# A change to a kernel

A Trainium2 kernel in raw Bass. Each change is traced through the code before it is run; then its result is given, and at the end why.

## The inputs

From the reference program:

~~~python
D_MODEL = 1024
BATCH = 1
SEQ = 256
DEPTH = 2
GRID_W = 64
CTX_LEN = 256
HEAD_DIM = 64
BLK = 128
WINDOW = 128
ROPE_THETA = 10000.0
EPS = 1e-6
NEG = -1e30
N_HEADS_A = 8
N_KV_A = 2
GROUP_A = N_HEADS_A // N_KV_A
N_HEADS_B = 8
N_KV_B = 2
GROUP_B = N_HEADS_B // N_KV_B
QA_W = N_HEADS_A * HEAD_DIM
KVA_W = N_KV_A * HEAD_DIM
QB_W = N_HEADS_B * HEAD_DIM
KVB_W = N_KV_B * HEAD_DIM
IN_AB = QA_W + 2 * KVA_W + QB_W + 2 * KVB_W
AB_SPLITS = (QA_W, QA_W + KVA_W, QA_W + 2 * KVA_W, QA_W + 2 * KVA_W + QB_W, QA_W + 2 * KVA_W + QB_W + KVB_W)
MIX_AB = QA_W + QB_W
N_HEADS_C = 8
DV_C = 2 * HEAD_DIM
IN_C = 3 * N_HEADS_C * DV_C
MIX_C = N_HEADS_C * DV_C
N_GROUPS = 4
EXPERTS_PER_GROUP = 8
N_EXPERTS = N_GROUPS * EXPERTS_PER_GROUP
TOP_K = 2
D_EXPERT = 512
N_EVEN = (DEPTH + 1) // 2
N_ODD = DEPTH // 2
NSA_HEADS = 8
NSA_KV_GROUPS = 2
NSA_HEAD_DIM = 64
NSA_BRANCHES = 3
CMP_BLOCK = 32
CMP_STRIDE = 16
CMP_HIDDEN = 256
SEL_BLOCK = 64
N_SELECT = 16
N_LOCAL = 2
MLA_HEADS = 8
def setup_inputs(seed=0):
    out = dict(first_inputs(seed))
    for name, value in second_inputs(seed + 1).items():
        if name != "x":
            out[name + "_2"] = value
    return out
def setup_inputs(seed=0):
    import zlib
    import numpy as np
    out = dict(_drawn_inputs(seed))
    spreads = {}
    factors = {'norm_mix': 3.235,
     'qn_a': 8.0,
     'kn_a': 8.0,
     'sink_a': 8.0,
     'qn_b': 8.0,
     'kn_b': 8.0,
     'qn_c': 6.568,
     'kn_c': 6.87,
     'lam_c': 2.722,
     'b_group': 5.61,
     'b_expert': 8.0,
     'cmp_pos_k_2': 7.8,
     'mla_q_norm_2': 8.0,
     'mla_kv_norm_2': 3.194,
     'nsa_out_norm_2': 4.353,
     'mla_out_norm_2': 4.192,
     'mlp_norm_2': 2.843}
    for name, (base, spread) in spreads.items():
        noise = np.random.default_rng([zlib.crc32(name.encode()), seed]).standard_normal(out[name].shape)
        drawn = base * np.exp(spread * noise) if base else spread * noise
        out[name] = __import__('jax').numpy.asarray(drawn.astype(out[name].dtype))
    for name, factor in factors.items():
        out[name] = (out[name] * factor).astype(out[name].dtype)
    return out
~~~

## The kernel

This version passes the check below. Parts that the changes do not touch are left out, as marked.

~~~python
from contextlib import ExitStack, contextmanager
import numpy as np
import concourse.bass as bass
from concourse import mybir
P = 128
D = 1024
KB = D // P
DEPTH = 2
SEQ = 256
CTX = 256
TOK = SEQ + CTX
HD = 64
NEG = -1e30
EPS = 1e-6
GROUPS, PER_GROUP, EXPERTS = 4, 8, 32
ROUTES = GROUPS + EXPERTS
SLOTS = 64
PAIRS = EXPERTS // 2
DFF = 4096
MOD_BLOCKS = 6 * D // 512
SCALE = HD ** -0.5
MLA_D = 96
MLA_SCALE = MLA_D ** -0.5
LAM_INIT = 0.8 - 0.6 * float(np.exp(-0.3))
IN2 = 1720
# ... lines 26 to 39 stand in the diff
    ("ident", 128), ("cos_ax", 128), ("sin_ax", 128), ("cos_a", 128), ("sin_a", 128), ("cos_b", 64), ("sin_b", 64),
    ("window", 512), ("causal", 128), ("cmp_add", 32), ("cmp_keep", 32), ("before", 128), ("ones", 128),
    ("slot", P), ("rank_e", EXPERTS), ("rank_g", GROUPS), ("fold", 2), ("block_diag", 8),
# ... lines 43 to 49 left out
def constants():
    c = {}
    part = np.arange(P)
    c["ident"] = np.eye(P)
# ... lines 54 to 56 left out
    half = HD // 2
# ... lines 58 to 61 left out
    for name, dim in (("a", HD), ("b", 32)):
# ... lines 63 to 80 left out
class Slots:
    def __init__(self):
        self.places, self.at, self.count, self.user = EARLY_PLACES, 0, 0, {}
    def resize(self, size):
        self.places, self.at = list(range(size)), 0
    def take(self):
        slot = self.places[self.at % len(self.places)]
        before = self.user.get(slot)
        self.user[slot] = self.count
# ... lines 90 to 92 left out
class Tally:
    def __init__(self, sem, unit=1):
        self.sem, self.unit, self.n, self.laps = sem, unit, 0, []
# ... lines 96 to 107 left out
def laps(eng, trips, per):
    with eng.Fori(0, trips) as i:
# ... lines 110 to 113 left out
        for t, m in per.items():
            assert t.n - start[t] == m, (t.sem, t.n - start[t], m)
# ... lines 116 to 118 left out
def build(nc, t):
# ... lines 120 to 124 left out
    with ctx:
        def sb(name, shape, dt=f32):
            return ctx.enter_context(nc.sbuf_tensor(name, shape, dt))
        def sem(name):
            return ctx.enter_context(nc.semaphore(name))
        par, con = sb("par", [P, par_w]), sb("con", [P, con_w])
# ... lines 131 to 133 left out
        gate = sb("gate", [P, 2, 2, D])
        rows = sb("rows", [P, 4, D])
        arena = sb("arena", [P, 18432])
        psum = ctx.enter_context(nc.psum_tensor("psum", [P, 8, 512], f32))
        def pa(name, at=0, width=None):
            o, w = par_at[name]
            return par[:, o + at:o + at + (width or w - at)]
        def co(name, at=0, width=None):
            o, w = con_at[name]
            return con[:, o + at:o + at + (width or w - at)]
        ident = co("ident")
# ... lines 145 to 154 left out
        gain8 = sb("gain8", [P, 6, HD])
        nsink = sb("nsink", [P, 8])
        lam = sb("lam", [P, 8])
# ... lines 158 to 216 left out
        spare = gate[:, :, :, :].rearrange("p a b n -> p (a b n)")
# ... lines 218 to 228 left out
        half_sums = [x.rearrange("p a n -> p (a n)").rearrange("p (s n) -> p s n", s=4)
                     for x in (rows[:, 0:2, :], rows[:, 2:4, :], hT[:, 0:4, :], hT[:, 4:8, :])]
        PRODUCTS = dict(p1=0, p2=1, p3=2, p5=3, p7=4, p6=5, p4=7)
# ... lines 232 to 237 stand in the diff
        whole_at[14] = hT[:, :, :].rearrange("p a n -> p (a n)")
        def slot_at(i):
            if i < RING:
# ... lines 241 to 243 left out
            if i < 10:
                return gate[:, i - 8, :, :].rearrange("p a n -> p (a n)")
            if i < 12:
# ... lines 247 to 252 stand in the diff
        mm_v, v_free = sem("mm_v"), sem("v_free")
        mm_a, a_free = sem("mm_a"), sem("a_free")
        v_step, a_step, p_step = sem("v_step"), sem("a_step"), sem("p_step")
        c_ready, mod_row = sem("c_ready"), sem("mod_row")
        x_tile = sem("x_tile")
        x_ready, ss_ready, rs_done, xn_ready, gain_ready = (sem(n) for n in ("x_ready", "ss_ready", "rs_done", "xn_ready", "gain_ready"))
        hs_ready, hs_done, rows_ready = sem("hs_ready"), sem("hs_done"), sem("rows_ready")
        att_s, att_m, att_e, att_t, att_tv, att_ta, att_pv, att_o = (
            sem(n) for n in ("att_s", "att_m", "att_e", "att_t", "att_tv", "att_ta", "att_pv", "att_o"))
        ab_scored, ab_biased, ab_exp, ab_inverse, ab_spread, ab_copied, ab_turned, ab_tv, ab_ta, ab_pv, ab_out = (
            sem("ab_" + n) for n in ("scored", "biased", "exp", "inverse", "spread", "copied", "turned", "tv", "ta", "pv", "out"))
        c_scored, c_biased, c_exp, c_mixed, c_turned, c_ta, c_pv, c_out = (
            sem("c_" + n) for n in ("scored", "biased", "exp", "mixed", "turned", "ta", "pv", "out"))
        routed, exp_ready, chosen, pick_ready, sil_ready = (
            sem(n) for n in ("routed", "exp_ready", "chosen", "pick_ready", "sil_ready"))
        final_in, c_in = sem("final_in"), sem("c_in")
# ... lines 269 to 275 stand in the diff
        half_in, half_ready, half_used, relu_done, sums_ready = (sem(n) for n in ("half_in", "half_ready", "half_used", "relu_done", "sums_ready"))
        o_turned, o_taken, mix_ready, mix_done = (sem(n) for n in ("o_turned", "o_taken", "mix_ready", "mix_done"))
        rounds_ready = sem("rounds_ready")
        late = [{n: sem(f"late_{n}{l}") for n in ("loaded", "free", "product", "v", "a", "step", "round", "added")} for l in range(2)]
        def row(src, off, n):
            return src[off:off + n]
# ... lines 282 to 307 left out
        def groups_2():
            out = []
            for m in (0, 1):
# ... lines 311 to 315 left out
                out.append(dict(nk=16, heads=parted, mask=(0, co("cmp_add", at=16 * m, width=16)), sink=None, dv=HD, scale=SCALE,
                                scores=[(q[h], half(kC, h)[:, h // 4, :]) for h in parted], pv_all=vBD, parted=True,
                                gate=(m, 0), keep=co("cmp_keep", at=16 * m, width=1), out=oA[:, m, 0:512], first=True))
                for kind in ("sel", "win", "mla"):
                    w = 0 if kind == "sel" else 1
                    for h0 in range(0, 8, 1024 // nk):
                        hs = list(range(h0, h0 + 1024 // nk))[:8]
                        g = dict(nk=nk, heads=hs, mask=(P * m, co("causal")), sink=None, dv=HD)
# ... lines 324 to 326 left out
                        if kind == "mla":
                            g.update(scale=MLA_SCALE, out=oA[:, m, 512 + HD * h0:512 + HD * (hs[-1] + 1)],
                                     scores=[(qM[0:MLA_D, h, P * m:P * m + P], kM[0:MLA_D, h, 0:nk]) for h in hs],
                                     pv=[[VM[:, b, HD * h:HD * h + HD] for b in range(m + 1)] for h in hs])
                        else:
                            v0 = VW2 if w else VS2
                            g.update(scale=SCALE, out=oA[:, m, HD * h0:HD * (h0 + len(hs))], gate=(m, 1 + w), first=False,
                                     scores=[(q[h], half(kSD, h)[:, w, h // 4, 0:nk]) for h in hs],
                                     pv=[[PR[:, b, v0 + HD * (h // 4):v0 + HD * (h // 4) + HD] for b in range(m + 1)] for h in hs])
                        out.append(g)
            return out
        AB = [dict(norm=[(0, 8, 0)], v=None, q=(0, 4, 0), k=None),
              dict(norm=[(0, 2, 1), (4, 4, 2)], v=(128, 128, 0), q=(256, 2, 4), k=(0, 0)),
              dict(norm=[(0, 4, 2), (4, 2, 3)], v=(384, 128, 128), q=(0, 2, 6), k=(256, 2))]
# ... lines 341 to 347 left out
        def flat(bank):
            return psum[:, bank:bank + 2, :].rearrange("p a n -> p (a n)")
# ... lines 350 to 356 stand in the diff
            ss, hs, step = Tally(ss_ready), Tally(hs_ready), Tally(p_step)
            step.n = 1
# ... lines 359 to 406 left out
            def dispatch():
                pool.wait_ge(x_zeroed, 16)
                pool.wait_ge(hrow_ready, 1)
# ... lines 410 to 415 left out
            rsqrt_heads(12, HD)
# ... lines 417 to 423 left out
            rsqrt_heads(2 * 2 + 2 * 4, HD)
# ... lines 425 to 438 left out
                rsqrt(rstd[:, 0, m:m + 1], sumsq[:, 0, m:m + 1], D).then_inc(rs_done, 1)
        @block.scalar
# ... lines 441 to 447 stand in the diff
            job = [0]
            own = {}
            def so_far(sem):
                return own.setdefault(sem.name, Tally(sem)).next()
# ... lines 452 to 455 left out
            def squares(tiles):
                for m, tile in enumerate(tiles):
# ... lines 458 to 496 left out
            def norm(n, which, tiles):
                act.wait_ge(gain_ready, n + 1)
                for r in (1, 0)[2 - len(tiles) // 2:]:
                    cols = slice(SEQ * (len(tiles) // 2 - 1 - r), SEQ * (len(tiles) // 2 - r))
                    for k in (2, 6):
                        act.wait_ge(mm_a, jobs.next())
                        bank = next_bank()
                        for j in range(2):
                            inst = act.activation(hT[:, k + j, cols], bank[:, SEQ * j:SEQ * j + SEQ], ACT.Identity,
                                                  bias=modT[n // 2][:, 24 * which + k + j, r:r + 1], scale=gain[:, which, k + j, r:r + 1])
                        inst.then_inc(a_free, 1)
                        act.wait_ge(a_free, so_far(a_free))
# ... lines 509 to 523 left out
            def project2(l):
# ... lines 525 to 535 left out
                def up_T(dst, m):
                    for j in range(2):
                        act.wait_ge(mm_a, jobs.next())
                        bank = next_bank()
                        act.activation(dst[0:MLA_D, 4 * j:4 * j + 4, P * m:P * m + P],
# ... lines 541 to 544 left out
                def compressed_T(m):
                    act.wait_ge(mm_a, jobs.next())
                    src = next_bank().rearrange("p (b n o) -> p b n o", b=4, o=2)
                    dst = kvT2[:, :, 64 * m:64 * m + 64]
                    act.activation(dst[0:64], src[0:64, :, :, 0], ACT.Copy)
                    act.activation(dst[64:128], src[64:128, :, :, 1], ACT.Copy).then_inc(a_free, 1)
                    act.activation(mark[:, 1:2], par[:, 0:1], ACT.Copy).then_inc(kv_turned, 1)
# ... lines 552 to 573 left out
            def mlp():
                for c in range(8):
# ... lines 576 to 582 left out
                    act.activation(mark[:, 1:2], par[:, 0:1], ACT.Copy).then_inc(relu_done, 1)
# ... lines 584 to 610 left out
            def attention(groups):
                def exps(g):
# ... lines 613 to 615 left out
                    if g["sink"] is not None:
# ... lines 617 to 624 left out
                for n in range(len(groups)):
# ... lines 626 to 629 left out
                    else:
                        act.activation(mark[:, 1:2], par[:, 0:1], ACT.Copy).then_inc(att_ta, 1)
# ... lines 632 to 667 left out
            def attention_c():
# ... lines 669 to 679 left out
                act.activation(exp_table[:, :], ident[:, 0:1], ACT.Exp)
# ... lines 681 to 690 left out
            def lam_exp():
                act.wait_ge(routed, routing.next())
                act.activation(lam[:, 2:4], lam[:, 0:2], ACT.Exp).then_inc(exp_ready, 1)
# ... lines 694 to 701 left out
            def moe(l):
# ... lines 703 to 707 left out
                if l:
                    squares([2, 3])
                    norm(3, 1, [2, 3])
# ... lines 711 to 732 left out
                act.activation(mark[:, 1:2], par[:, 0:1], ACT.Copy).then_inc(hrow_ready, 1)
# ... lines 734 to 753 left out
                with laps(act, PAIRS // 2 - 1, {jobs: 6, chunks: 12, own[sil_ready.name]: 2, own[a_free.name]: 6}):
# ... lines 755 to 761 left out
                with act.If(count > 0):
                    with laps(act, nt, {product: 5 * EXPERTS, mine: 3 * EXPERTS}):
                        with laps(act, EXPERTS, {product: 5, mine: 3}):
# ... lines 765 to 770 left out
                            act.wait_ge(s["product"], product.next(2))
                            act.activation(yLate[:, 0:512], psum[:, 7, :], ACT.Copy).then_inc(s["a"], 1)
                            act.wait_ge(s["a"], so_far(s["a"]))
# ... lines 774 to 781 stand in the diff
            store_gates(1)
            chunks.n += 4
            moe(0)
# ... lines 785 to 806 left out
        def _(dve):
# ... lines 808 to 813 left out
            def so_far(sem):
                return own.setdefault(sem.name, Tally(sem)).next()
# ... lines 816 to 818 left out
            def gains2():
                for name, at, n in (("attn_norm", G_ATTN, D), ("q_norm", G_Q, 256), ("kv_norm", G_KV, 256),
                                    ("mix_norm", G_MIX, 512), ("mlp_norm", G_MLP, D)):
                    w = par_at[name][1]
                    inst = dve.tensor_scalar(g2[:, at:at + w], pa(name), n ** 0.5, None, ALU.mult)
# ... lines 824 to 831 stand in the diff
                dve.tensor_scalar(nsink[:, :], pa("sink"), -1.0, None, ALU.mult)
                dve.tensor_scalar(slot_base[:, :], co("rank_e"), -float(SLOTS), float(SLOTS * EXPERTS), ALU.mult, ALU.add)
                dve.tensor_tensor(LP[:, 0:P], ident, co("slot"), ALU.mult).then_inc(v_step, 1)
                dve.wait_ge(v_step, so_far(v_step))
                dve.tensor_reduce(spill[:, :], LP[:, 0:P], AX, ALU.add).then_inc(v_step, 1)
                dve.wait_ge(v_step, so_far(v_step))
                dve.tensor_scalar(spill[:, :], spill[:, :], float(SLOTS * EXPERTS), None, ALU.add)
                dve.tensor_scalar(sub8[:, :], pa("subln"), (1 - LAM_INIT) * 128 ** 0.5, None, ALU.mult).then_inc(v_step, 1)
                dve.wait_ge(v_step, so_far(v_step))
            def mod_gains(l, w):
                g = pa(("norm_mix", "norm_ffn")[w], at=KB * l, width=KB)[:, :, None].to_broadcast([P, KB, 2])
# ... lines 843 to 854 left out
            def with_bias(l, c, bank):
                bias = pa("b_mod", at=6 * KB * l, width=6 * KB)[:, 4 * c:4 * c + 4, None].to_broadcast([P, 4, 2])
# ... lines 857 to 880 left out
            def norm(n, which, tiles):
                dve.wait_ge(gain_ready, n + 1)
                for r in (1, 0)[2 - len(tiles) // 2:]:
                    cols = slice(SEQ * (len(tiles) // 2 - 1 - r), SEQ * (len(tiles) // 2 - r))
                    for k in (0, 4):
                        dve.wait_ge(mm_v, jobs.next())
                        bank = next_bank()
                        for j in range(2):
                            inst = dve.tensor_scalar(hT[:, k + j, cols], bank[:, SEQ * j:SEQ * j + SEQ], gain[:, which, k + j, r:r + 1],
                                                     modT[n // 2][:, 24 * which + k + j, r:r + 1], ALU.mult, ALU.add)
                        inst.then_inc(v_free, 1)
                        dve.wait_ge(v_free, so_far(v_free))
# ... lines 893 to 906 left out
            def h64(ap, n=HD):
                return ap.rearrange("p (h n) -> p h n", n=n)
            def rope(dst, src, heads, n, cos, sin):
                m = n // 2
                s, a, b = h64(src, n), h64(TA[:, 0:heads * n], n), h64(TB[:, 0:heads * n], n)
# ... lines 912 to 915 left out
                return dve.tensor_tensor(h64(dst, n), a, b, ALU.add)
            def head_norm(bank, gains, keep=None, n=HD):
# ... lines 918 to 932 left out
                for h0, nh, g in gains:
                    x = h64(TX)[:, h0:h0 + nh, :]
                    inst = dve.tensor_tensor(x, x, gain8[:, g:g + 1, :].to_broadcast([P, nh, HD]), ALU.mult)
                inst.then_inc(v_step, 1)
                dve.wait_ge(v_step, so_far(v_step))
            def heads_ab():
                for j in range(12):
# ... lines 940 to 954 left out
                    head_norm(bank, b["norm"], keep)
                    r = R[j % 2]
                    if tile >= 2:
                        tab = slice(HD * (tile - 2), HD * (tile - 2) + HD)
                        inst = rope(r, TX, 8, HD, co("cos_ax")[:, tab], co("sin_ax")[:, tab])
                    else:
                        inst = dve.tensor_copy(r, TX)
                    if b["k"]:
# ... lines 963 to 965 left out
                        inst = dve.tensor_copy(KDUP[j % 2].rearrange("p (g s n) -> p g s n", g=2, s=2),
                                               h64(r[:, k0:k0 + P])[:, :, None, :].to_broadcast([P, 2, 2, HD]))
# ... lines 968 to 978 left out
            def heads_c():
                j = 0
                scaled_half(0)
                for c in range(6):
                    if c == 1:
                        turned_half(1, 0, 0)
                    tiles = (2, 3) if c < 2 else (0, 1, 2, 3)
                    for tile in tiles:
# ... lines 987 to 996 left out
                        if tile >= 2:
                            tab = slice(HD * (tile - 2), HD * (tile - 2) + HD)
                            inst = rope(R[j % 2], TX, 8, HD, co("cos_ax")[:, tab], co("sin_ax")[:, tab])
# ... lines 1000 to 1004 left out
            def attention(l, groups):
                def maxima(g):
# ... lines 1007 to 1028 left out
                    if g["sink"] is None:
                        dve.tensor_scalar(nbias[:, b, 0:heads], mx[:, b, 0:heads], -g["scale"], None, ALU.mult).then_inc(att_m, 1)
                        dve.wait_ge(att_m, so_far(att_m))
                    else:
                        h = g["sink"]
# ... lines 1034 to 1042 left out
                def output(g):
# ... lines 1044 to 1047 left out
                    if g["sink"] is not None:
# ... lines 1049 to 1057 left out
                    if "gate" in g:
                        m, branch = g["gate"]
# ... lines 1060 to 1063 left out
                    if "gate" in g and not g["first"]:
# ... lines 1065 to 1089 left out
            def attention_ab():
                def maxima(n):
# ... lines 1092 to 1106 left out
                    sink = nsink[:, g["head"]:g["head"] + heads].rearrange("p (t s) -> p s t", s=2)
                    top, bias = (x[:, b, 0:heads].rearrange("p (s t) -> p s t", s=2) for x in (mx, nbias))
                    dve.tensor_tensor(bias, top, sink, ALU.min).then_inc(v_step, 1)
                    dve.wait_ge(v_step, so_far(v_step))
                    dve.tensor_tensor(top, bias, sink, ALU.subtract).then_inc(ab_biased, 1)
# ... lines 1112 to 1147 left out
            def attention_c():
# ... lines 1149 to 1152 left out
                def inverse(n):
# ... lines 1154 to 1157 left out
                    dve.scalar_tensor_tensor(rden[:, b, 2:3], rden[:, b, 1:2], lam[:, 7:8], psums[:, b, 0:1], ALU.mult, ALU.mult).then_inc(v_step, 1)
# ... lines 1159 to 1173 left out
            def differential():
                lp = pa("lam").rearrange("p (a n) -> p a n", a=4)
                dve.tensor_tensor(LP[:, 0:128].rearrange("p (a n) -> p a n", a=2), lp[:, 0:4:2, :], lp[:, 1:4:2, :], ALU.mult).then_inc(v_step, 1)
# ... lines 1177 to 1182 stand in the diff
                dve.tensor_scalar(lam[:, 6:7], lam[:, 4:5], LAM_INIT, None, ALU.add).then_inc(v_step, 1)
                dve.wait_ge(v_step, so_far(v_step))
                dve.tensor_scalar(lam[:, 7:8], lam[:, 6:7], -1.0, None, ALU.mult).then_inc(v_step, 1)
                dve.wait_ge(v_step, so_far(v_step))
# ... lines 1187 to 1199 left out
            def outputs_T(nt, blocks):
                for k in blocks:
                    dve.wait_ge(mm_v, jobs.next())
                    bank = next_bank()
# ... lines 1204 to 1210 stand in the diff
                        mod_rows(11, 4, 1)
                        mod_columns(1, 11, 1)
                        take_gates(1, 0)
                        take_gates(1, 1)
                    for tile in tiles:
# ... lines 1216 to 1220 left out
                        dve.tensor_tensor(TMP, bank, gate[:, which, 1 if tile < 2 else 0, cols], ALU.mult).then_inc(v_free, 1)
                        dve.wait_ge(v_free, so_far(v_free))
                        done = x_tile if c else v_step
                        dve.tensor_tensor(X[:, tile, cols], X[:, tile, cols], TMP, ALU.add).then_inc(done, 1)
                        dve.wait_ge(done, so_far(done))
                        if c and len(tiles) == 4 and tile:
# ... lines 1227 to 1232 left out
            def choose(l, nt):
# ... lines 1234 to 1237 left out
                def one_hot(dst, src, best, rank, w, scratch):
                    dve.tensor_tensor(scratch, src, over(best, w), ALU.is_equal).then_inc(v_step, 1)
# ... lines 1240 to 1244 left out
                    dve.tensor_tensor(dst, scratch, over(tab(2, 1, 8), w), ALU.is_equal).then_inc(v_step, 1)
# ... lines 1246 to 1308 left out
            def late_rows(l, nt, count):
# ... lines 1310 to 1315 left out
                with dve.If(count > 0):
# ... lines 1317 to 1349 left out
                    for tile in range(nt):
                        f, x = facc[:, tile, :], X[:, tile + 2 * l, :]
                        dve.tensor_tensor(f, f, expert_gate(l, tile), ALU.mult).then_inc(s["round"], 1)
                        dve.wait_ge(s["round"], so_far(s["round"]))
                        dve.tensor_tensor(x, x, f, ALU.add).then_inc(s["round"], 1)
# ... lines 1355 to 1361 stand in the diff
                dve.memset(counted[:, nt, :], 0.0).then_inc(v_step, 1)
                dve.wait_ge(v_step, so_far(v_step))
                if l:
                    scaled_rows(nt)
                    norm(2 * l + 1, 1, tiles)
                totals = choose(l, nt)
                dve.wait_ge(cleared, l + 1)
                def selector(dst, e0, weigh, signal):
                    d = dst[:, 0:nt, :].rearrange("p t (e s) -> p t e s", e=2)
                    for e in range(2):
                        slots = co("slot", width=SLOTS)[:, None, :].to_broadcast([P, nt, SLOTS])
                        col = route[:, 13, 0:nt, bass.ds(e0 + e, 1)].to_broadcast([P, nt, SLOTS])
                        inst = dve.tensor_tensor(d[:, :, e, :], slots, col, ALU.is_equal)
# ... lines 1375 to 1432 left out
                        dve.tensor_tensor(x, x, f, ALU.add).then_inc(v_step, 1)
                        dve.wait_ge(v_step, so_far(v_step))
# ... lines 1435 to 1441 stand in the diff
                    dve.wait_ge(sil_ready, silus.next())
                    dve.tensor_tensor(act_by_quarter, quarters(bank), quarters(siluG), ALU.mult).then_inc(v_free, 1)
# ... lines 1444 to 1470 left out
                with laps(dve, PAIRS // 2 - 1, {jobs: 2 * (per_pair - 2), chunks: 12, silus: 2, **mine}) as i:
# ... lines 1472 to 1476 left out
                for tile in ORDER[l]:
                    for h in range(2):
# ... lines 1479 to 1483 left out
                        done = x_tile if h else v_step
                        dve.tensor_tensor(x, x, f, ALU.add).then_inc(done, 1)
                        dve.wait_ge(done, so_far(done))
# ... lines 1487 to 1490 left out
            def scaled_T(dst, bank, g):
                return dve.tensor_tensor(dst, bank.rearrange("p (k n) -> p k n", k=4), g2[:, g:g + 4, None].to_broadcast([P, 4, P]), ALU.mult)
# ... lines 1493 to 1520 left out
            def rotated(dst, src, heads, cos, sin):
# ... lines 1522 to 1524 left out
                dve.tensor_tensor(a, src, cos[:, None, :].to_broadcast([P, heads, n]), ALU.mult)
                dve.tensor_tensor(b[:, :, 0:m], src[:, :, m:n], sin[:, None, 0:m].to_broadcast([P, heads, m]), ALU.mult)
                dve.tensor_tensor(b[:, :, m:n], src[:, :, 0:m], sin[:, None, m:n].to_broadcast([P, heads, m]), ALU.mult).then_inc(v_step, 1)
                dve.wait_ge(v_step, so_far(v_step))
                return dve.tensor_tensor(dst, a, b, ALU.add)
            def project2(l):
# ... lines 1531 to 1547 left out
                def angles(m):
                    return [co(n, at=HD * m, width=HD) for n in ("cos_a", "sin_a")]
# ... lines 1550 to 1569 left out
                def query_up(m):
# ... lines 1571 to 1577 left out
                    part = q.rearrange("p (h n) -> p h n", h=8)[:, :, HD:MLA_D]
                    turned_row(rotated(part, part, 8, *small_angles(m)))
                def doubled(dst, src):
                    return dve.tensor_copy(dst, h64(src)[:, :, None, :].to_broadcast([P, 2, 2, HD]))
# ... lines 1582 to 1587 left out
                def kv_up(m):
                    k = k_rows[m].rearrange("p (h n) -> p h n", h=8)
                    for j in range(2):
                        kv = taken(m and j, 1).rearrange("p (h n) -> p h n", h=4)
                        dve.tensor_copy(k[:, 4 * j:4 * j + 4, 0:HD], kv[:, :, 0:HD])
                        dve.tensor_copy(h64(VM[:, m, 256 * j:256 * j + 256]), kv[:, :, HD:P]).then_inc(v_free, 1)
                        dve.wait_ge(v_free, so_far(v_free))
                    turned_row(dve.tensor_copy(k[:, :, HD:MLA_D], kpe[:, m:m + 1, :].to_broadcast([P, 8, 32])))
# ... lines 1596 to 1624 left out
                windows_of(0, "pos_k")
                windows_of(1, "pos_v")
                window(1)
                chunks.n += 4
            def compress():
# ... lines 1630 to 1633 left out
                for j in range(2):
                    src = t4[:, 1, j, 0:30].rearrange("p (g i) -> p g i", g=2)[:, :, None, :].to_broadcast([P, 2, 2, 15])
                    for s in range(2):
                        inst = dve.tensor_copy(hv[:, j, 4 * s:4 * s + 4, 0:15].rearrange("p (g h) i -> p g h i", g=2), src)
# ... lines 1638 to 1643 left out
                dve.tensor_tensor(vBD, bank[:, None, 64:128].to_broadcast([P, 8, HD]),
                                  co("block_diag")[:, :, None].to_broadcast([P, 8, HD]), ALU.mult).then_inc(v_free, 1)
# ... lines 1646 to 1728 left out
                dve.tensor_scalar(spare[:, D:2 * D], spare[:, D:2 * D], D ** 0.5, None, ALU.mult).then_inc(v_step, 1)
                dve.wait_ge(v_step, so_far(v_step))
            def final_norm(m):
# ... lines 1732 to 1747 stand in the diff
            mod_rows(10, 4, 1)
            mod_columns(1, 6)
            mod_columns(1, 8)
# ... lines 1751 to 1771 left out
        def _(pe):
            v_done, a_done = Tally(v_free), Tally(a_free)
            vi, ai, slots = [0], [0], Slots()
# ... lines 1775 to 1787 left out
            def weights(n):
                out = []
                for _ in range(n):
                    slot, _ = slots.take()
# ... lines 1792 to 1796 left out
            def transpose(out, in_):
                return pe.transpose(out, in_, ident)
# ... lines 1799 to 1826 left out
            def norm(nt):
                for half in range(nt // 2):
                    pe.wait_ge(xn_ready, xn_in.next(2))
                    for k in range(0, KB, 2):
                        if k % 4:
                            pe.wait_ge(a_free, a_done.value(back=3))
                            bank = a_bank()
                        else:
                            pe.wait_ge(v_free, v_done.value(back=3))
                            bank = v_bank()
                        for j in range(2):
                            for m in range(2):
                                inst = transpose(bank[:, SEQ * j + P * m:SEQ * j + P * m + P], xn[:, 2 * half + m, P * (k + j):P * (k + j) + P])
                        inst.then_inc(mm_a if k % 4 else mm_v, 1)
# ... lines 1841 to 1853 left out
            def row_T(m):
                pe.wait_ge(x_tile, x_done.next())
                pe.wait_ge(v_free, v_done.value(back=3))
                for h, bank, done in ((0, v_bank(), mm_v), (1, a_bank(), mm_a)):
# ... lines 1858 to 1861 left out
                    inst.then_inc(done, 1)
# ... lines 1863 to 1870 left out
            def heads(blocks, tiles_of, turn, modulate=False, context_behind=None):
# ... lines 1872 to 1874 left out
                for c in range(blocks):
# ... lines 1876 to 1879 left out
                    tiles = tiles_of(c)
                    for tile in tiles:
                        if modulate and c and tile == tiles[0]:
# ... lines 1883 to 1886 left out
                        columns512(w, tile, tile == tiles[-1])
# ... lines 1888 to 2005 left out
            def attention_ab():
# ... lines 2007 to 2023 left out
                def spread(n):
# ... lines 2025 to 2028 left out
                    for j in range(4):
                        for s in range(2):
                            column = inv_unit[:, g["unit"] % 2, j, s:s + 1].to_broadcast([P, HD])
                            inst = pe.matmul(half(psum, s)[:, 7, P * j:P * j + P], column, ident, start=True, stop=True)
# ... lines 2033 to 2041 left out
                def values(n):
# ... lines 2043 to 2049 left out
                    v = HD * g["kv"]
                    for b in range(blocks):
                        for s in range(2):
                            inst = pe.matmul(half(o, s), vA[:, b, v:v + HD], pT[:, s, :, b, :], start=b == 0, stop=b == blocks - 1)
# ... lines 2054 to 2102 left out
            def output(tiles):
                nt = len(tiles)
# ... lines 2105 to 2122 left out
                for c in range(2):
                    if c and nt == 4:
                        slots.resize(RING)
# ... lines 2126 to 2179 left out
            def moe(l):
                nt = 4 - 2 * l
                wr = pa("w_route", at=KB * ROUTES * l, width=KB * ROUTES).rearrange("p (k e) -> p k e", k=KB)
                def logits(bank, tiles):
                    for m in tiles:
# ... lines 2185 to 2188 left out
                if l:
                    norm(nt)
# ... lines 2191 to 2215 left out
                def gather(b, h, first=False):
                    for k in range(4):
                        for m in range(nt):
# ... lines 2219 to 2221 left out
                            if first and l == 0 and kk + m == 0:
                                inst.then_inc(x_turned, 1)
# ... lines 2224 to 2234 left out
                def matrices(k):
                    out = []
                    for _ in range(2):
                        slot, _ = slots.take()
# ... lines 2239 to 2260 left out
                def turn_share(b):
                    bank = v_bank()
                    for m in range(nt):
                        inst = transpose(bank[:, P * m:P * m + P], share[:, b, m, :])
                        if l == 0 and m == 0:
                            inst.then_inc(x_turned, 1)
# ... lines 2267 to 2315 left out
                slots.places, slots.at = WHOLE_PLACES, 0
                if l == 0:
                    tallies.update({f: 1 for f in fetched})
                with laps(pe, PAIRS // 2 - 1, tallies):
# ... lines 2320 to 2327 left out
                slots.resize(RING)
# ... lines 2329 to 2414 left out
            def compress():
# ... lines 2416 to 2418 left out
                for j in range(2):
                    inst = pe.transpose(bank[:, 64 * j:64 * j + 62], hid[0:62, P * j:P * j + P], ident[0:62, 0:62])
# ... lines 2421 to 2494 left out
            pe.wait_ge(consts_in, 16)
# ... lines 2496 to 2498 left out
            norm(4)
            heads(3, lambda c: all4, turn_ab, modulate=True)
            slots.places, slots.at = MIDDLE_PLACES, 0
# ... lines 2502 to 2524 left out
        def _(sp):
            freed = Tally(used)
            slots = Slots()
            def load(src):
                slot, before = slots.take()
                if before is not None:
                    freed.n = before + 1
                    sp.wait_ge(used, freed.value())
                dst = slot_at(slot)[:, 0:src.shape[1] * src.shape[2]].rearrange("p (k n) -> p k n", k=src.shape[1])
                sp.dma_start(dst, src).then_inc(loaded[slot], 16)
            def tokens():
                sp.dma_start(X[:, 2:4, :], t["x"][0].rearrange("(t p) n -> p t n", p=P)).then_inc(x_in, 16)
                sp.dma_start(X[:, 0:2, :], t["ctx"][0].rearrange("(t p) n -> p t n", p=P)).then_inc(x_in, 16)
            def matrix(w, cols, first=0):
# ... lines 2539 to 2548 stand in the diff
                    if j < 4:
                        return rows_of(t["w1" if j < 2 else "w3"][l, expert], KB, 0, KB)
                    return rows_of(t["w2"][l, expert], 4, 0, 4)
                def load_whole(pair, j):
                    slot, before = slots.take()
                    freed.n = before + 1
                    sp.wait_ge(used, freed.value())
                    src = matrix_of(pair, j)
                    sp.dma_start(whole_at[slot].rearrange("p (k n) -> p k n", k=src.shape[1]), src).then_inc(loaded[slot], 16)
                turned = Tally(x_turned)
                def token_rows(pair, b):
                    sp.dma_start(x_slots[b], x_rows[bass.ds(P * pair, P), :]).then_inc(x_fetched[b], 16)
                for j in (0, 2, 3, 1, 4, 5):
                    slot = WHOLE_PLACES[j]
                    if j == 1:
                        sp.wait_ge(x_ready, 1 + 2 * l)
                    elif j == 4:
                        sp.wait_ge(ss_ready, 3 + 3 * l)
                    elif j == 5:
                        sp.wait_ge(hrow_ready, 1 + l)
                    if j < 5:
                        sp.wait_ge(used, max(slots.user[slot], slots.user[slot + 1]) + 1)
                    src = matrix_of(0, j)
                    sp.dma_start(whole_at[slot].rearrange("p (k n) -> p k n", k=src.shape[1]), src).then_inc(loaded[slot], 16)
                for j, slot in enumerate(WHOLE_PLACES):
                    slots.user[slot] = slots.count + j
                slots.places, slots.at, slots.count = WHOLE_PLACES, 0, slots.count + 6
                if l == 0:
                    sp.wait_ge(x_scattered, 16 * 8)
                    token_rows(1, 1)
                first, after = slots.count, PAIRS // 2 - 1
                with sp.Fori(0, after) as i:
                    freed.laps, turned.laps = [(i, 12)], [(i, 2)]
                    for j in range(6, 18):
                        load_whole(2 * i + j // 6, j % 6)
                        if l == 0 and j in (7, 13):
                            turned.n = j // 6
                            sp.wait_ge(x_turned, turned.value())
                            token_rows(2 * i + 1 + j // 6, j // 6 - 1)
                    freed.laps = turned.laps = []
                slots.count = first + 12 * after
# ... lines 2590 to 2605 stand in the diff
                rounds = sp.value_load(late_rounds[0:1, 0:1], min_val=0, max_val=nt)
                free.n = 1
                with sp.If(rounds > 0):
                    freed.n = slots.count
                    sp.wait_ge(used, freed.value())
                    with laps(sp, nt, {free: EXPERTS}):
                        with laps(sp, EXPERTS, {free: 1}) as e:
                            sp.wait_ge(late[l]["free"], free.value())
                            for j in range(6):
                                if j < 4:
                                    src = rows_of(t["w1" if j < 2 else "w3"][l, bass.ds(e, 1)], KB, 4 * (j % 2), 4)
                                else:
                                    src = rows_of(t["w2"][l, bass.ds(e, 1)], 4, 2 * (j - 4), 2)
                                dst = ring[:, j, :].rearrange("p (k n) -> p k n", k=4 if j < 4 else 2)
                                sp.dma_start(dst, src).then_inc(late[l]["loaded"], 16)
                            free.n += 1
                sp.end_ifs()
                sp.wait_ge(late[l]["free"], rounds * EXPERTS + 1)
# ... lines 2624 to 2636 left out
                        load(t[w][l, 1024 * h:1024 * h + 1024, :].rearrange("(k p) n -> p k n", p=P))
            def mlp(l):
                matrix(t["w_ff1_2"][l], 8)
# ... lines 2640 to 2650 stand in the diff
            slots.places, slots.at = MIDDLE_PLACES, 0
            sp.wait_ge(xn_ready, 4)
            matrix(t["w_mod"][1], 8, 6)
            sp.wait_ge(ab_scored, 1)
            matrix(t["w_mod"][1], 11, 8)
            matrix(t["w_out_ab"][0], 1)
            sp.wait_ge(used, slots.user[13] + 1)
            tokens()
            sp.wait_ge(used, max(slots.user[8], slots.user[9]) + 1)
            gate_load(gate[:, 0], 0, 0, 2)
            slots.resize(RING)
            matrix(t["w_mod"][1], 12, 11)
            matrix(t["w_out_ab"][0], 2, 1)
            experts(0)
            matrix(t["w_in_c"][0], 6)
            matrix(t["w_out_c"][0], 2)
# ... lines 2667 to 2674 left out
            sp.wait_ge(x_ready, 7)
            sp.dma_start(spare[:, D:2 * D], t["final_norm_2"].rearrange("(a n) -> a n", a=1).to_broadcast([P, D])).then_inc(final_in, 16)
            for m in range(2):
                sp.wait_ge(x_ready, 8 + m)
                sp.dma_start(t["out"][0, P * m:P * m + P, :], rows[:, m, :]).then_inc(out_done, 16)
            sp.wait_ge(out_done, 32)
def lay_out(inputs):
# ... lines 2682 to 2692 left out
    v = {
        "c": blocks(cc), "norm_mix": by_feature(g["norm_mix"]), "norm_ffn": by_feature(g["norm_ffn"]),
        "head_gain": everywhere(heads), "sink": everywhere(g["sink_a"]), "lam": everywhere(g["lam_c"]),
# ... lines 2696 to 2699 left out
        "kv_norm": by_feature(g["mla_kv_norm_2"]), "b_mod": by_feature(g["b_mod"]),
        "mix_norm": by_feature(np.concatenate([g["nsa_out_norm_2"], g["mla_out_norm_2"]], -1)),
        "mlp_norm": by_feature(g["mlp_norm_2"]),
        "pos_k": by_feature(g["cmp_pos_k_2"]), "pos_v": by_feature(g["cmp_pos_v_2"]),
# ... lines 2704 to 2708 left out
WEIGHTS = ["x", "ctx", "w_mod", "w_in_ab", "w_out_ab", "w_in_c", "w_out_c", "w1", "w3", "w2",
           "w_in_2", "w_q_up_2", "w_kv_up_2", "cmp_w1_k_2", "cmp_w1_v_2", "w_out_2", "w_ff1_2", "w_ff2_2", "final_norm_2"]
def arrays_of(inputs):
    arrays = {n: np.ascontiguousarray(inputs[n]) for n in WEIGHTS}
    arrays["params"] = lay_out(inputs)
    arrays["consts"] = np.ascontiguousarray(constants())
# ... lines 2715 to 2725 left out
~~~

## The check

Each version is built for the chip and then run in the instruction-level simulator with its race detector on. The run must end, and the outputs must be finite and agree with the reference within bounds. A version can fail by a data race, a semaphore race, a deadlock, NaN or inf, wrong values, a read of memory that it has not written, or a refusal by the build. The simulator fills memory that was never written with NaN and refuses most reads of bytes that still belong to an earlier tile. The race detector takes semaphore waits and drains, with what follows from them, as order. Queue order serves between TensorE's matmuls and transposes, except in the row-tile case below; on another engine it does not order a compute instruction's write after an earlier compute instruction's read, whatever the distance. It also counts as data races, when nothing orders them, two engines on one PSUM bank and 32-partition quadrant, reads included; two matmuls from different row tiles of one tiling mode into one bank and quadrant; and two Pool instructions in which different Q7 cores both read or both write the same 16 partitions, the cores being counted from each operand's start partition. A wait on an engine's compute instruction covers its earlier compute instructions. Most reads of SBUF or PSUM bytes last written under another tensor's name are refused, padding included.

## Change 1, to the kernel above

~~~diff
--- before.py
+++ after.py
@@ -26,14 +26,15 @@
 IN2_PAD = 2048
 Q2, KC2, VC2, KS2, VS2, KW2, VW2, GA2, CQ2, CKV2, KR2 = 0, 512, 640, 768, 896, 1024, 1152, 1280, 1304, 1560, 1688
 RING = 6
+FIRST_PARAMS = 2 * KB + 2 * KB + 2 * 6 * KB
 WHOLE_PLACES = [0, 8, 2, 4, 6, 14]
 MIDDLE_PLACES = [12, 13, 8, 9, 6, 7, 0, 1, 2, 3, 4, 5]
 EARLY_PLACES = [0, 1, 2, 3, 4, 5, 8, 9, 10, 11]
 CHUNK = 4 * 512
 PARAMS = [
-    ("c", 2 * KB), ("norm_mix", 2 * KB), ("norm_ffn", 2 * KB), ("head_gain", 6 * HD), ("sink", 8), ("lam", 4 * HD),
+    ("c", 2 * KB), ("norm_mix", 2 * KB), ("b_mod", 2 * 6 * KB), ("norm_ffn", 2 * KB), ("head_gain", 6 * HD), ("sink", 8), ("lam", 4 * HD),
     ("subln", 1), ("w_route", 2 * KB * ROUTES), ("b_route", 2 * ROUTES), ("attn_norm", 2 * KB), ("q_norm", 4),
-    ("kv_norm", 2), ("b_mod", 2 * 6 * KB), ("mix_norm", 2 * KB), ("mlp_norm", 2 * KB), ("pos_k", 32), ("pos_v", 32),
+    ("kv_norm", 2), ("mix_norm", 2 * KB), ("mlp_norm", 2 * KB), ("pos_k", 32), ("pos_v", 32),
     ("cmp_w2k", 2 * 2 * 128), ("cmp_w2v", 2 * 2 * 64),
 ]
 CONSTS = [
@@ -232,6 +233,7 @@
         g2 = sb("g2", [P, 56])
         G_ATTN, G_Q, G_KV, G_MIX, G_MLP = 0, 16, 20, 22, 38
         x_slots = [arena[:, 15360 + D * b:15360 + D * b + D] for b in range(2)]
+        expert_gates = arena[:, 15360:17408].rearrange("p (r n) -> p r n", r=2)
         whole_at = {i: ring[:, i:i + 2, :].rearrange("p a n -> p (a n)") for i in (0, 2, 4)}
         whole_at[6] = rows[:, :, :].rearrange("p a n -> p (a n)")
         whole_at[8] = gate[:, :, :, :].rearrange("p a b n -> p (a b n)")
@@ -247,6 +249,7 @@
                 return arena[:, 12288 + CHUNK * (i - 10):12288 + CHUNK * (i - 9)]
             return X[:, 2 * (i - 12):2 * (i - 12) + 2, :].rearrange("p a n -> p (a n)")
         params_in, consts_in, x_in, out_done = (sem(n) for n in ("params_in", "consts_in", "x_in", "out_done"))
+        first_in = sem("first_in")
         zeroed = sem("zeroed")
         loaded = [sem(f"loaded{i}") for i in range(max(WHOLE_PLACES) + 1)]
         used = sem("used")
@@ -269,7 +272,7 @@
         cleared, blanked, x_zeroed, x_placed, x_scattered, x_turned = (sem(n) for n in ("cleared", "blanked", "x_zeroed", "x_placed", "x_scattered", "x_turned"))
         x_fetched = [sem(f"x_fetched{b}") for b in range(2)]
         c_normed, c_squared, c_rooted, c_last = (sem("c_" + n) for n in ("normed", "squared", "rooted", "last"))
-        hrow_ready = sem("hrow_ready")
+        hrow_ready, expert_gate_in = sem("hrow_ready"), sem("expert_gate_in")
         gate_columns, gate_turned, gate_taken, gate_stored, gate_in = (
             sem("gate_" + n) for n in ("columns", "turned", "taken", "stored", "in"))
         kv_turned = sem("kv_turned")
@@ -350,7 +353,7 @@
         block = ctx.enter_context(nc.Block())
         @block.gpsimd
         def _(pool):
-            pool.dma_start(con[:, :], t["consts"]).then_inc(consts_in, 16)
+            pool.dma_start(ident, t["consts"][:, 0:P]).then_inc(consts_in, 16)
             pool.memset(cpad[:, :, :], 0.0).then_inc(zeroed, 1)
             pool.memset(blank, 0.0).then_inc(blanked, 1)
             pool.memset(mhalf[:, :], -0.5).then_inc(p_step, 1)
@@ -441,7 +444,7 @@
         def _(act):
             c_w = par_at["c"][1]
             act.dma_start(par[:, 0:c_w], t["params"][:, 0:c_w]).then_inc(c_in, 16)
-            act.dma_start(par[:, c_w:], t["params"][:, c_w:]).then_inc(params_in, 16)
+            act.dma_start(par[:, c_w:FIRST_PARAMS], t["params"][:, c_w:FIRST_PARAMS]).then_inc(first_in, 16)
             jobs, chunks = Tally(mm_a), Tally(used)
             exps_in, routing = Tally(att_m), Tally(routed)
             turned = Tally(att_t)
@@ -774,8 +777,8 @@
                             product.n += 1
                 act.end_ifs()
             start()
+            norm(0, 0, [0, 1, 2, 3])
             lam_exp()
-            norm(0, 0, [0, 1, 2, 3])
             heads_ab()
             attention_ab()
             chunks.n += 24 + 24 + 6
@@ -824,8 +827,7 @@
                 inst.then_inc(v_step, 1)
                 dve.wait_ge(v_step, so_far(v_step))
             def init():
-                dve.wait_ge(params_in, 16)
-                dve.wait_ge(consts_in, 16)
+                dve.wait_ge(params_in, 32)
                 gains = pa("head_gain").rearrange("p (a n) -> p a n", a=6)
                 dve.tensor_scalar(gain8[:, 0:6:2, :], gains[:, 0:6:2, :], HD ** 0.5 * SCALE, None, ALU.mult)
                 dve.tensor_scalar(gain8[:, 1:6:2, :], gains[:, 1:6:2, :], HD ** 0.5, None, ALU.mult)
@@ -1177,6 +1179,7 @@
                 dve.wait_ge(v_step, so_far(v_step))
                 dve.tensor_reduce(lam[:, 0:2], LP[:, 0:128].rearrange("p (a n) -> p a n", a=2), AX, ALU.add).then_inc(routed, 1)
                 dve.wait_ge(routed, so_far(routed))
+            def differential_weight():
                 dve.wait_ge(exp_ready, exp_in.next())
                 dve.tensor_tensor(lam[:, 4:5], lam[:, 2:3], lam[:, 3:4], ALU.subtract).then_inc(v_step, 1)
                 dve.wait_ge(v_step, so_far(v_step))
@@ -1204,7 +1207,7 @@
                     dve.tensor_scalar(hT[:, k, 0:P * nt], bank[:, 0:P * nt], sub8[:, 0:1], None, ALU.mult).then_inc(v_free, 1)
                     dve.wait_ge(v_free, so_far(v_free))
             def add_output(which, tiles):
-                dve.wait_ge(gate_in, 16 if len(tiles) == 4 else 48)
+                dve.wait_ge(gate_in, 16 if len(tiles) == 4 else 32)
                 for c in range(2):
                     cols = slice(512 * c, 512 * c + 512)
                     if c and len(tiles) == 4:
@@ -1355,7 +1358,7 @@
                         dve.wait_ge(s["round"], so_far(s["round"]))
                 dve.end_ifs()
             def expert_gate(l, tile):
-                return gate[:, 1, 1 if tile + 2 * l < 2 else 0, :]
+                return expert_gates[:, 1 if tile + 2 * l < 2 else 0, :]
             def moe(l):
                 nt = 4 - 2 * l
                 tiles = [0, 1, 2, 3][2 * l:]
@@ -1435,7 +1438,7 @@
                 def pair(b, e0, share_next=True, pick_next=True, ends=False):
                     add_pair(spots[:-1] if l == 0 else spots)
                     if ends:
-                        dve.wait_ge(gate_in, 48 + 16 * l)
+                        dve.wait_ge(expert_gate_in, 16 + 16 * l)
                         settled(ORDER[l][:nt // 2])
                     dve.wait_ge(used, chunks.next(4))
                     bank = next_bank()
@@ -1732,16 +1735,18 @@
                 dve.wait_ge(rs_done, norms_done.next())
                 dve.scalar_tensor_tensor(rows[:, m, :], X[:, 2 + m, :], rstd[:, 0, m:m + 1], spare[:, D:2 * D], ALU.mult, ALU.mult).then_inc(x_ready, 1)
                 dve.wait_ge(x_ready, so_far(x_ready))
-            init()
-            gains2()
-            differential()
+            dve.wait_ge(first_in, 16)
             scaled_rows(4)
             for c in (0, 2):
                 mod_rows(c)
                 mod_columns(0, c)
             mod_gains(0, 0)
             norm(0, 0, [0, 1, 2, 3])
+            init()
+            gains2()
+            differential()
             heads_ab()
+            differential_weight()
             attention_ab()
             mod_rows(6)
             mod_rows(8, 2)
@@ -2539,10 +2544,10 @@
                 for c in range(first, cols):
                     for src in cols512(w, c):
                         load(src)
-            def gate_load(dst, w, l, n):
+            def gate_load(dst, w, l, n, done=gate_in):
                 sp.wait_ge(gate_stored, 32 * l + 32)
                 src = gate_rows[w:w + 1, l, 0:n].to_broadcast([P, n, D])
-                sp.dma_start(dst, src).then_inc(gate_in, 16)
+                sp.dma_start(dst, src).then_inc(done, 16)
             def experts(l):
                 def matrix_of(pair, j):
                     expert = bass.ds(2 * pair + j % 2, 1)
@@ -2590,16 +2595,17 @@
                 for slot in WHOLE_PLACES:
                     slots.user[slot] += 12 * (after - 1)
                 for j in range(6, 12):
+                    if j == 10:
+                        if l == 0:
+                            sp.wait_ge(x_turned, PAIRS)
+                        gate_load(expert_gates[:, 0:2 - l], 1, l, 2 - l, expert_gate_in)
                     load_whole(PAIRS - 2 + j // 6, j % 6)
                 for slot in WHOLE_PLACES:
                     slots.user[slot + 1] = slots.user[slot]
                 slots.resize(RING)
-                sp.wait_ge(used, slots.user[8] + 1)
                 if l == 0:
-                    gate_load(gate[:, 1], 1, 0, 2)
+                    sp.wait_ge(used, slots.user[8] + 1)
                     gate_load(gate[:, 0, 0:1], 0, 1, 1)
-                else:
-                    gate_load(gate[:, 1, 0:1], 1, 1, 1)
                 nt = 4 - 2 * l
                 free = Tally(late[l]["free"])
                 sp.wait_ge(rounds_ready, l + 1)
@@ -2640,11 +2646,13 @@
                 for c in range(8):
                     load(rows256(t["w_ff2_2"][l], c))
                     load(rows256(t["w_ff2_2"][l], 8 + c))
-            matrix(t["w_mod"][0], 2)
             tokens()
-            matrix(t["w_mod"][0], 4, 2)
+            matrix(t["w_mod"][0], 4)
             for c in range(3):
                 matrix(t["w_in_ab"][0], c + 1, c)
+                if c == 0:
+                    sp.dma_start(con[:, P:], t["consts"][:, P:]).then_inc(params_in, 16)
+                    sp.dma_start(par[:, FIRST_PARAMS:], t["params"][:, FIRST_PARAMS:]).then_inc(params_in, 16)
                 matrix(t["w_mod"][0], 6 + 2 * c, 4 + 2 * c)
                 matrix(t["w_mod"][1], 2 * c + 2, 2 * c)
             matrix(t["w_mod"][0], 12, 10)
~~~

### Trace

**Step 1. The hunks in order.**
- `FIRST_PARAMS` = 16 + 16 + 96 = 128 is new, and `b_mod` moves ahead of `norm_ffn` in `PARAMS`.
- `expert_gates` = arena columns 15360 to 17408, two rows of 1024.
- Two semaphores are new, `first_in` and `expert_gate_in`.
- Pool loads only `ident` (128 columns) under `consts_in`.
- ACT loads `par[:, 16:128]` under `first_in`.
- ACT runs `norm` before `lam_exp`.
- `init` waits `params_in` 32 and no longer waits `consts_in`.
- `differential` is split, and `differential_weight` holds its second half.
- The `gate_in` threshold becomes 32. `expert_gate` reads `expert_gates`, and the `ends` wait is on `expert_gate_in`.
- DVE runs `scaled_rows`, the first modulation and `norm` before `init`, `gains2` and `differential`.
- `gate_load` gains `done`, and the expert gate is loaded at j == 10. The old gate[:, 1] loads go, with the l == 1 wait on `used`.
- SP issues `tokens()` first, and loads the rest of `con` and `par` after `w_in_ab` column block 0.

**Step 2. Parameter layout.** Is every byte of `par` loaded once? The pieces are 0:16 (`c_in`), 16:128 (`first_in`) and 128: (`params_in`). `lay_out` fills by name through a dict. The order there does not visibly follow `PARAMS`, and the packing lines are left out. `mod_gains` reads `norm_mix` (columns 16 to 31) and `with_bias` reads `b_mod` (32 to 127). Both lie under `first_in`, which DVE waits on before `scaled_rows(4)`. The `mark` copies read only `par[:, 0:1]`.

**Step 3. Constants.** `ident` is first in `CONSTS` and 128 wide, so `t["consts"][:, 0:P]` and `con[:, P:]` tile the table. PE waits `consts_in` 16. DVE reads `ident` in `init` (`LP[:, 0:P], ident, co("slot")`) without that wait. Is it ordered? DVE's `norm` has waited `mm_v` on PE transposes issued after `pe.wait_ge(consts_in, 16)`, so order follows through PE. `co("slot")`, `rank_e` and `cos_ax` follow `params_in` 32. Two DMAs share `params_in`, but the only printed wait asks for the full 32, so no partial count can pass it.

**Step 4. Could the late parameter loads starve?** Before them SP loads 4 `w_mod` column blocks, 2 chunks each, and one `w_in_ab` block of 2. That is 10 chunks over ten `EARLY_PLACES`, none needing a `used` wait. The two DMAs therefore issue without any compute. DVE's early modulation needs only the first 8 chunks. Moving `tokens()` leaves the chunk order unchanged.

**Step 5. The exponent exchange.** DVE: `norm`, `init`, `differential` (`routed` +1), `heads_ab`, then wait on `exp_ready`. ACT: `norm`, wait on `routed`, Exp into `lam[:, 2:4]`, `heads_ab`. ACT's wait depends on DVE work that needs nothing ACT does afterwards, and both finish `norm` first. The first `routed` and `exp_ready` counts keep their order. `lam[:, 7:8]` is read only in attention C. No cycle.

**Step 6. `LP` at its new time.** DVE now writes `LP` while PE may still transpose `xn` for the ACT job k = 6, since DVE's last wait is on k = 4. Does `LP` share bytes with `xn`? Its definition is in lines left out. What can be said is that it is not in a place loaded early, because the old `init` was equally unordered with those loads. This remains a risk without a printed line against it.

**Step 7. Expert gates against the token slots.** The two rows are exactly `x_slots[0]` and `x_slots[1]`. In the l = 0 loop, i = 0 waits `x_turned` 1 then loads pair 2 into slot 0, and waits 2 then loads pair 3 into slot 1. Middle trip i = 3: waits 7 and 8, loads pairs 8 and 9. Last trip i = 6: waits 13 and 14, loads pairs 14 and 15. So value k + 1 means pair k has left its slot, and pairs 14 and 15 have left theirs at 15 and 16. `sp.wait_ge(x_turned, PAIRS)` is 16, which covers both slots.

**Step 8. Can that wait deadlock?** At j == 10 pair 15 has its four w1/w3 matrices but no w2. PE must turn the token rows before the w1 product, though the increment sits on `turn_share`, whose call site is left out. DVE's `ends` wait stands before its `used` wait for four chunks. The old code passed the same point only after SP saw slot 8 of pair 15 used (`slots.user[8] + 1`), hence PE ran into pair 15's w1 without DVE going further. A turn placed before the products therefore completes. A turn placed after w2 would hang, and no printed line puts it there.

**Step 9. Counts and indices of the gates.** `expert_gate_in` reaches 16 for l = 0 and 32 for l = 1, matching `16 + 16 * l`. `gate_in` reaches 16 from `gate[:, 0]` and 32 from `gate[:, 0, 0:1]`, matching 16 and 32. Layer 0 loads rows 0 and 1; `tile < 2` picks row 1. Layer 1 loads row 0, and tiles 0 and 1 with `2 * l` added pick row 0. `gate_load` waits `gate_stored` 32 and 64 as before. Broadcast source and destination are both [P, n, 1024].

**Step 10. Lifetime of the gate rows.** After layer 0, DVE finishes every tile of `ORDER[0]` before `heads_c` starts `scaled_half(0)`. ACT arena writes of the next stage follow DVE work issued after that `scaled_half(0)`. In layer 1 no token rows are fetched (`l == 0` guards them), and the load follows many `used` waits past attention C. Whether late-row buffers alias the region is in lines left out.

**Step 11. Removed waits.** The l == 1 wait on `slots.user[8] + 1` protected a load into `gate[:, 1]` that is gone. For l == 0 it still stands in front of the load into `gate[:, 0, 0:1]`, whose row overlaps place 8.

**Step 12. Weighing.** No printed line yields a certain failure. The riskiest new access is the DMA into `expert_gates` over `x_slots`, closed by `sp.wait_ge(x_turned, PAIRS)`. Behind it stand two unseen points, the home of `LP` and the place of `turn_share`. The forecast is a pass, with a race or a hang as the likeliest alternatives.

Verdict before the run: it passes the check (chance of passing: 70 in 100).

### Result

The version passed the check.

## Why change 1 passed

A near version failed with a semaphore race:

~~~text
SemaphoreRace: DVE (I-3013) waits for semaphore $191 gate_in >= 32, which can be met by SP (I-11535) (incremented it to 32) and also by SP (I-11542) (incremented it to 48): on hardware the wait may pass after either.
~~~

From that version to this one:

~~~diff
--- before.py
+++ after.py
@@ -273,5 +273,5 @@
         x_fetched = [sem(f"x_fetched{b}") for b in range(2)]
         c_normed, c_squared, c_rooted, c_last = (sem("c_" + n) for n in ("normed", "squared", "rooted", "last"))
-        hrow_ready = sem("hrow_ready")
+        hrow_ready, expert_gate_in = sem("hrow_ready"), sem("expert_gate_in")
         gate_columns, gate_turned, gate_taken, gate_stored, gate_in = (
             sem("gate_" + n) for n in ("columns", "turned", "taken", "stored", "in"))
@@ -1208,5 +1208,5 @@
                     dve.wait_ge(v_free, so_far(v_free))
             def add_output(which, tiles):
-                dve.wait_ge(gate_in, 16 if len(tiles) == 4 else 48)
+                dve.wait_ge(gate_in, 16 if len(tiles) == 4 else 32)
                 for c in range(2):
                     cols = slice(512 * c, 512 * c + 512)
@@ -1439,5 +1439,5 @@
                     add_pair(spots[:-1] if l == 0 else spots)
                     if ends:
-                        dve.wait_ge(gate_in, 32 + 32 * l)
+                        dve.wait_ge(expert_gate_in, 16 + 16 * l)
                         settled(ORDER[l][:nt // 2])
                     dve.wait_ge(used, chunks.next(4))
@@ -2545,8 +2545,8 @@
                     for src in cols512(w, c):
                         load(src)
-            def gate_load(dst, w, l, n):
+            def gate_load(dst, w, l, n, done=gate_in):
                 sp.wait_ge(gate_stored, 32 * l + 32)
                 src = gate_rows[w:w + 1, l, 0:n].to_broadcast([P, n, D])
-                sp.dma_start(dst, src).then_inc(gate_in, 16)
+                sp.dma_start(dst, src).then_inc(done, 16)
             def experts(l):
                 def matrix_of(pair, j):
@@ -2599,5 +2599,5 @@
                         if l == 0:
                             sp.wait_ge(x_turned, PAIRS)
-                        gate_load(expert_gates[:, 0:2 - l], 1, l, 2 - l)
+                        gate_load(expert_gates[:, 0:2 - l], 1, l, 2 - l, expert_gate_in)
                     load_whole(PAIRS - 2 + j // 6, j % 6)
                 for slot in WHOLE_PLACES:
~~~

`gate_load` now takes `done`, so the expert gates no longer count on `gate_in`. In layer 0, SP issues the load into `expert_gates` at `j == 10` and then, after `sp.wait_ge(used, slots.user[8] + 1)`, the load into `gate[:, 0, 0:1]`. That `used` value reports one chunk of the last pair; no printed line makes it follow DVE's `ends` wait, which stands before DVE's own chunk wait.

In the near version both loads raised `gate_in`, to 32 and to 48, and DVE waited for 32. The message names those increments: either could satisfy the wait. Here DVE waits `expert_gate_in` at `16 + 16 * l`, while `gate_in` carries only 16 and 32, read by `add_output`. The second `gate_in` load follows waits on expert work, which needs the output of the first `add_output`. The second expert load belongs to layer 1, behind the `w_in_c` and `w_out_c` loads and layer 1's own expert matrices, whose `used` waits need work that follows layer 0's experts. Its wait for `gate_stored` 64 gives no such order, since the layer 0 load into `gate[:, 0, 0:1]` already waits for that value.

The rule comes from the message. The Trainium skill gives the chip's reason: two DMAs in flight on one semaphore can fill each other's count, so a wait may pass before the first has landed. The data side is held by `sp.wait_ge(x_turned, PAIRS)`, which comes before the overwrite of both `x_slots`.

The trace in hindsight. The forecast was right. Steps 7 and 9 carried it: the slot reuse and the counts 16 and 32 on each semaphore recount correctly. Step 9 matched totals but did not ask whether a later increment could meet the same wait, the fault the separate semaphore removes; step 12 ranked the data overwrite first, then `LP` and `turn_share`, and did not name this risk. Step 8 says "the increment sits on `turn_share`"; the printed code also raises `x_turned` in `gather`, under `first and l == 0 and kk + m == 0`. Steps 6, 8 and 10 left doubts on left-out lines: the home of `LP`, the call site of `turn_share`, the late-row buffers. The passing run reported no race or hang from any of them; it does not show where `LP` lies.

To carry over. When a change moves a DMA ahead of another that raises the same semaphore, check for each wait on it that the next increment cannot be issued until that wait has passed, or until the increments that the wait counts have been waited for; matching totals do not show this, and a separate semaphore takes that pair of loads out of the question.
